# A change to a kernel

A Trainium2 kernel in raw Bass. Each change is traced through the code before it is run; then its result is given, and at the end why.

## The inputs

From the reference program:

~~~python
D_MODEL = 1024
BATCH = 1
SEQ = 256
DEPTH = 2
N_HEADS_A = 8
HEAD_DIM_A = 64
KV_LATENT = 256
IDX_HEADS = 8
IDX_DIM = 64
TOPK_MAX = 256
Q_BLOCK = 128
SSM_D_INNER = 1024
SSM_HEADS = 16
SSM_HEAD_DIM = SSM_D_INNER // SSM_HEADS
SSM_GROUPS = 2
SSM_STATE = 128
SSM_CONV = 4
SSM_CHUNK = 128
SC_WIDTH = D_MODEL
SC_CONV = 3
D_FF = -(-8 * D_MODEL // (3 * 256)) * 256
EPS = 1e-6
A_SIZES = (N_HEADS_A * HEAD_DIM_A, KV_LATENT, IDX_HEADS * IDX_DIM, IDX_DIM, IDX_HEADS)
B_SIZES = (SSM_D_INNER, SSM_D_INNER + 2 * SSM_GROUPS * SSM_STATE, SSM_HEADS)
D_IN_EVEN = sum(A_SIZES) + sum(B_SIZES)
D_OUT_EVEN = N_HEADS_A * HEAD_DIM_A + SSM_D_INNER
DEPTH_2 = 1
NORM_EPS = 1e-6
HG_HEADS = 4
HG_KDIM = 128
HG_VDIM = 128
HG_CHUNK = 64
HG_WIDTH = HG_HEADS * HG_KDIM
ATT_GROUPS = ((128, 1), (512, 4), (2048, 16))
ATT_N_GROUPS = 3
ATT_HEADS_PER_GROUP = 4
ATT_HEAD_DIM = 64
ATT_BLOCK = 128
ATT_WIDTH = ATT_N_GROUPS * ATT_HEADS_PER_GROUP * ATT_HEAD_DIM
PEER_HEADS = 8
def setup_inputs(seed=0):
    out = dict(first_inputs(seed))
    for name, value in second_inputs(seed + 1).items():
        if name != "x":
            out[name + "_2"] = value
    return out
def setup_inputs(seed=0):
    import zlib
    import numpy as np
    out = dict(_drawn_inputs(seed))
    spreads = {}
    factors = {'l0_kv_norm': 4.246,
     'l1_ffn_norm': 2.712,
     'norm1_g_2': 2.761,
     'hg_norm_g_2': 13.186,
     'hg_lb_logits_2': 43.493,
     'q_norm_g_2': 6.319,
     'k_norm_g_2': 25.147,
     'norm2_g_2': 24.288}
    for name, (base, spread) in spreads.items():
        noise = np.random.default_rng([zlib.crc32(name.encode()), seed]).standard_normal(out[name].shape)
        drawn = base * np.exp(spread * noise) if base else spread * noise
        out[name] = __import__('jax').numpy.asarray(drawn.astype(out[name].dtype))
    for name, factor in factors.items():
        out[name] = (out[name] * factor).astype(out[name].dtype)
    return out
~~~

## The kernel

This version passes the check below. Parts that the changes do not touch are left out, as marked.

~~~python
from contextlib import ExitStack
import concourse.bass as bass
import numpy as np
from concourse import mybir
ALU = mybir.AluOpType
ACT = mybir.ActivationFunctionType
AX = mybir.AxisListType
F32 = mybir.dt.float32
F32R = mybir.dt.float32r
U32 = mybir.dt.uint32
P = 128
S = 256
NT = S // P
D = 1024
# ... lines 15 to 17 left out
EPS = 1e-6
# ... lines 19 to 22 left out
AHEAD = 2
H_A, DH_A, KV = 8, 64, 256
# ... lines 25 to 30 left out
DH_B = 64
# ... lines 32 to 149 left out
    for name, bank, iters in bank_turns():
# ... lines 151 to 155 left out
TURNS = count_turns()
def build(nc, stream, x, vec, row, row2, small_w, kv_w, br_w, key_w, out):
# ... lines 158 to 162 left out
    with ctx:
        ring = sb("ring", [P, SLOTS, UNIT])
        X = sb("X", [P, NT, D])
        XN = sb("XN", [P, NT, D])
# ... lines 167 to 170 left out
        ident = sb("ident", [P, P])
# ... lines 172 to 181 left out
        stat = sb("stat", [P, 8])
        gstat = sb("gstat", [P, 16])
# ... lines 184 to 190 left out
        ARENA = NKEYS * S
# ... lines 192 to 224 left out
        final_gain = arena[:, ARENA - D:ARENA]
# ... lines 226 to 232 left out
        HT = b.take(4 * S)
# ... lines 234 to 240 left out
        RN = b.take(12 * S)
# ... lines 242 to 282 left out
        halves_used = sem("halves_used")
# ... lines 284 to 290 left out
        def ev(name):
            if name not in events:
                events[name] = sem(name)
            return events[name]
        def number(phase, e, i=0, k=1, more=0):
            p = PHASES[phase]
            return k * (p.first + e) + more if isinstance(i, int) and i == 0 else \
                i * (k * p.units) + (k * (p.first + e) + more)
        def slot(phase, e):
            return (PHASES[phase].first + e) % SLOTS
        def turn_of(phase, e, i=0, more=0):
# ... lines 302 to 304 left out
        def unit_in(phase, e, i=0):
            return loaded[slot(phase, e)], turn_of(phase, e, i, 1) * 16
# ... lines 307 to 310 left out
        def unit_used(phase, e, i=0):
            return halves_used, number(phase, e, i, 2, 2)
        def half_slot(phase, e, k):
            return (2 * (PHASES[phase].first + e) + k) % HSLOTS
        def before_turn(name, i=0):
            bank, n, _ = TURNS[name]
            return bank_free[bank], i + n
        def fills(name):
            return bank_full[TURNS[name][0]], 1
        def full(name, i=0):
            bank, _, n = TURNS[name]
# ... lines 322 to 324 left out
        def read_out(name, i=0):
            bank, n, _ = TURNS[name]
            return bank_free[bank], i + (n + 1)
        def bank(name):
            return psum[TURNS[name][0]]
# ... lines 330 to 346 left out
        def over_chunks(eng, name, chunks, m, up, body, chain=None, per=0, second=None):
# ... lines 348 to 370 left out
        def _(sp):
            for t in range(NT):
                sp.dma_start(X[:, t, :], x[t * P:(t + 1) * P, :]).then_inc(ev("x_loaded"), 16)
# ... lines 374 to 389 left out
            for t in range(NT):
                sp.dma_start(out[t * P:(t + 1) * P, :], X[:, t, :]).then_inc(stored, 16)
            sp.wait_ge(stored, 16 * NT)
        @block.gpsimd
        def _(pool):
            chain = Chain(pool, pool_chain)
            pool.dma_start(rows[:], row.partition_broadcast(P)).then_inc(ev("rows_loaded"), 16)
            pool.dma_start(final_gain, row2.partition_broadcast(P)).then_inc(ev("final_gain_loaded"), 16)
# ... lines 398 to 422 left out
            for p in PHASES.values():
# ... lines 424 to 439 left out
                if p.name == "l2_token":
                    pool.wait_ge(ev("x_final"), NT)
                    pool.dma_start(keys, key_w).then_inc(ev("keys_loaded"), 16)
                if p.name == "l2_gates":
# ... lines 444 to 446 left out
        def _(pe):
            mm = nc.tensor.matmul
            def transposes(name, blocks):
                pe.wait_ge(*before_turn(name))
                for q, v in enumerate(blocks):
# ... lines 452 to 461 stand in the diff
                for n, (a, b) in enumerate(((w[0], x[0]), (w[1], x[0]), (w[0], x[1]))):
                    if swap:
                        a, b = b, a
# ... lines 465 to 469 left out
            def feature(dst, phase, e, i=0):
                for half in range(2):
                    pe.wait_ge(*half_split(phase, e, i, half))
                    for c in range(4):
                        k = 4 * half + c
                        last = passes(dst, weights(phase, e, half, slice(c * P, (c + 1) * P)),
                                      (h_hi[:, k, :], h_lo[:, k, :]), k == 0, k == KC - 1)
                    last.then_inc(halves_used, 1)
            def token(names, phase, e):
                for name in names:
                    pe.wait_ge(*before_turn(name))
                for u in range(2):
                    for half in range(2):
# ... lines 483 to 490 left out
                        last.then_inc(halves_used, 1)
            def rows_product(n, phase, e, lhs, first, final, i=0):
                for h in range(2):
# ... lines 494 to 498 left out
                    last.then_inc(halves_used, 1)
            def chunk_of_h(k):
                return h_hi[:, k, :], h_lo[:, k, :]
            def attention(name, n, logits, values):
                for i in range(n + 2):
                    if i < n:
                        for bk, parts in enumerate(logits(i)):
                            pe.wait_ge(*before_turn(f"{name}_s{i}_{bk}"))
                            for q, k, at, w in parts:
                                last = mm(bank(f"{name}_s{i}_{bk}")[:, at:at + w], q, k, start=True, stop=True)
                            last.then_inc(*fills(f"{name}_s{i}_{bk}"))
                    if 1 <= i <= n:
                        lg, _, v = values(i - 1)
# ... lines 512 to 515 left out
                    if i >= 2:
                        _, pt, v = values(i - 2)
                        pe.wait_ge(*before_turn(f"{name}_o{i - 2}"))
                        for bk in range((len(v) + 3) // 4):
                            pe.wait_ge(*read_out(f"{name}_pT{i - 2}_{bk}"))
# ... lines 521 to 523 left out
                        last.then_inc(*fills(f"{name}_o{i - 2}"))
            def mixer0():
# ... lines 526 to 532 left out
                last.then_inc(*fills("small"))
# ... lines 534 to 540 left out
                for t, heads, name in INDEX_BANKS:
                    pe.wait_ge(*before_turn(name))
# ... lines 543 to 547 left out
                    last.then_inc(*fills(name))
                pe.wait_ge(ev("latents"), NT)
                transposes("cT", [CN[:, t, cc * P:(cc + 1) * P] for cc in range(2) for t in range(NT)])
                with pe.Fori(0, 2) as i:
                    for p in range(4):
                        pe.wait_ge(*before_turn(f"feat{p}", i))
                        for e in range(2):
                            feature(bank(f"feat{p}")[:, e * S:(e + 1) * S], "l0_feature", 2 * p + e, i)
                for k in range(4):
                    pe.wait_ge(*before_turn(f"z_{k}"))
# ... lines 558 to 561 left out
                for m in range(4):
                    if m % 2 == 0:
                        pe.wait_ge(*before_turn(f"KT{m // 2}"))
# ... lines 565 to 568 left out
                    if m % 2:
                        last.then_inc(*fills(f"KT{m // 2}"))
                for t in range(NT):
                    pe.wait_ge(*before_turn(f"V{t}"))
# ... lines 573 to 575 left out
                    last.then_inc(*fills(f"V{t}"))
# ... lines 577 to 598 left out
                pe.wait_ge(*before_turn("cb"))
# ... lines 600 to 603 left out
                last.then_inc(*fills("cb"))
                pe.wait_ge(ev("a_ready"), 1)
                pe.wait_ge(*before_turn("acs"))
# ... lines 607 to 609 left out
                mm(bank("acs")[:, 32:48], ones[:], dts[:, 64:80], start=True, stop=True).then_inc(*fills("acs"))
                pe.wait_ge(ev("xe_ready"), 1)
                pe.wait_ge(*read_out("BT"))
                for g in range(2):
                    pe.wait_ge(*before_turn(f"st{g}"))
                    mm(bank(f"st{g}")[:], BT[:, g * P:(g + 1) * P], XE[:, g * 512:(g + 1) * 512],
                       start=True, stop=True).then_inc(*fills(f"st{g}"))
                for i in range(9):
                    if i < 8:
                        t, q = i // 4, i % 4
                        pe.wait_ge(*before_turn(f"ab{i}"))
# ... lines 621 to 624 left out
                        last.then_inc(*fills(f"ab{i}"))
                    if i >= 1:
                        t, q = (i - 1) // 4, (i - 1) % 4
                        name = f"yd{(i - 1) // 2}"
                        if q % 2 == 0:
                            pe.wait_ge(*before_turn(name))
# ... lines 631 to 639 left out
                for g in range(2):
                    pe.wait_ge(*before_turn(f"yo{g}"))
                    mm(bank(f"yo{g}")[:], CV[:, 10 + g, P:2 * P], PREV[:, g, :], start=True,
                       stop=True).then_inc(*fills(f"yo{g}"))
# ... lines 644 to 687 left out
            def short_conv():
                def up(phase, e, q, turn, i):
                    pe.wait_ge(*before_turn(f"sc_up{q}", turn))
                    pe.wait_ge(*before_turn(f"sc_gate{q}", turn))
# ... lines 692 to 699 left out
            def mixer2():
                for k in range(4):
                    pe.wait_ge(*before_turn(f"tok_{k}"))
# ... lines 703 to 705 left out
                with pe.Fori(0, 3) as i:
                    for p in range(4):
                        pe.wait_ge(*before_turn(f"mix{p}", i))
                        for e in range(2):
                            feature(bank(f"mix{p}")[:, e * S:(e + 1) * S], "l2_mix", 2 * p + e, i)
                with pe.Fori(0, 2) as i:
                    for p in range(4):
                        pe.wait_ge(*before_turn(f"gates{p}", i))
# ... lines 714 to 716 left out
                for t in range(NT):
                    pe.wait_ge(*before_turn(f"same{t}"))
# ... lines 719 to 723 left out
                    last.then_inc(*fills(f"same{t}"))
# ... lines 725 to 728 left out
                for j in range(2):
                    pe.wait_ge(*before_turn(f"A{j}"))
# ... lines 731 to 734 left out
                    last.then_inc(*fills(f"A{j}"))
# ... lines 736 to 740 left out
                for n in range(3):
                    pe.wait_ge(*before_turn(f"kv{n}"))
# ... lines 743 to 746 left out
                    last.then_inc(*fills(f"kv{n}"))
# ... lines 748 to 750 left out
                for j in range(2):
                    pe.wait_ge(*before_turn(f"ho{j}"))
# ... lines 753 to 764 left out
                    last.then_inc(*fills(f"ho{j}"))
                for j in range(2):
                    pe.wait_ge(*read_out(f"ho{j}"))
                    pe.wait_ge(*before_turn(f"hss{j}"))
                    mm(bank(f"hss{j}")[:], ones[:], HT[:, j * 512:(j + 1) * 512], start=True,
                       stop=True).then_inc(*fills(f"hss{j}"))
                pe.wait_ge(ev("qk_sq"), 1)
                for j in range(6):
                    pe.wait_ge(*before_turn(f"nss{j}"))
                    mm(bank(f"nss{j}")[:], block64[:], RN[:, j * 512:(j + 1) * 512], start=True,
                       stop=True).then_inc(*fills(f"nss{j}"))
# ... lines 776 to 795 left out
                for j in range(4):
                    pe.wait_ge(*before_turn(f"bra{j}"))
# ... lines 798 to 802 left out
                    last.then_inc(*fills(f"bra{j}"))
                    pe.wait_ge(*before_turn(f"brb{j}"))
# ... lines 805 to 809 left out
                    last.then_inc(*fills(f"brb{j}"))
                pe.wait_ge(ev("merged"), 4)
                for k in range(4):
                    pe.wait_ge(*before_turn(f"acc5_{k}"))
                for k in range(8):
                    rows_product("acc5", "l2_out", k, chunk_of_h(k), k == 0, k == 7)
            def experts():
                with pe.Fori(0, 2) as i:
                    for q in range(2):
                        pe.wait_ge(*before_turn(f"pq{q}", i))
# ... lines 820 to 824 left out
                for j in range(8):
                    t, h0, half = j // 4, 4 * (j % 4 // 2), slice(64 * (j % 2), 64 * (j % 2) + 64)
                    pe.wait_ge(*before_turn(f"ps{j}"))
# ... lines 828 to 831 left out
                    last.then_inc(*fills(f"ps{j}"))
                for phase, at in (("peer_early0", 0), ("peer_early1", PHASES["peer_early0"].iters)):
                    with pe.Fori(0, PHASES[phase].iters) as i:
                        for q in range(4):
                            pe.wait_ge(*before_turn(f"early{q}", i + at))
                            feature(bank(f"early{q}")[:, 0:S], phase, q, i)
                for t in range(NT):
                    pe.wait_ge(ev("chosen"), t + 1)
                    pe.wait_ge(*before_turn(f"sel{t}"))
                    transposes(f"sel{t}", [SEL[:, t, w, :] for w in range(3)])
                with pe.Fori(0, G_ITERS) as i:
                    for g in range(GROUPS_OF_4):
                        name, turn = f"G{g % 2}", i * (GROUPS_OF_4 // 2) + g // 2
                        pe.wait_ge(*before_turn(name, turn))
# ... lines 846 to 849 left out
                        last.then_inc(*fills(name))
                def up(phase, e, q, turn, i):
                    pe.wait_ge(*before_turn(f"peer_up{q}", turn))
# ... lines 853 to 873 left out
            norm(6, 6)
            experts()
        @block.scalar
# ... lines 877 to 899 stand in the diff
                if gain:
                    for j in range(4):
                        act.wait_ge(*full(f"hT{n}_{j}"))
                        A(h_hi[:, 2 * j, :], bank(f"hT{n}_{j}")[:, 0:S], ACT.Copy, scale=vcol(gain, 2 * j))
                        A(h_hi[:, 2 * j + 1, :], bank(f"hT{n}_{j}")[:, S:2 * S], ACT.Copy,
                          scale=vcol(gain, 2 * j + 1)).then_inc(ev("h_high"), 1)
            def attention(name, lg, pt, widths):
                n = len(widths)
                for i in range(n + 1):
                    if i < n:
                        act.wait_ge(ev(f"{name}_max"), i + 1)
                        A(lg[:, i % 2, 0:widths[i]], lg[:, i % 2, 0:widths[i]], ACT.Exp, bias=att[:, i % 4:i % 4 + 1],
                          accum_out=att[:, 4 + i % 4:5 + i % 4]).then_inc(ev(f"{name}_weights"), 1)
                    if i >= 1:
                        w = widths[i - 1]
                        for bk in range((w + 511) // 512):
                            act.wait_ge(*full(f"{name}_pT{i - 1}_{bk}"))
                            w1 = min(512, w - 512 * bk)
                            A(pt[:, (i - 1) % 2, 512 * bk:512 * bk + w1], bank(f"{name}_pT{i - 1}_{bk}")[:, 0:w1],
# ... lines 919 to 930 stand in the diff
                follow("l0_index", 6)
                for t in range(NT):
                    act.wait_ge(*read_out(f"ckv{t}"))
                    A(RL[:, t * 256:(t + 1) * 256], CN[:, t, :], ACT.Square,
                      accum_out=gstat[:, t:t + 1]).then_inc(ev("latent_ssq"), 1)
                act.wait_ge(ev("latent_ms"), 1)
                A(gstat[:, 4:6], gstat[:, 2:4], ACT.Sqrt).then_inc(ev("latent_rms"), 1)
                for j in range(6):
                    if j == 0:
                        act.wait_ge(ev("latent_ssq"), NT)
                    act.wait_ge(*full(f"il{j}"))
                    A(RL[:, j * 512:(j + 1) * 512], bank(f"il{j}")[:], ACT.Relu).then_inc(*frees(f"il{j}"))
                act.wait_ge(*full("cT"))
                A(CT.rearrange("p c t -> p (c t)"), bank("cT")[:], ACT.Copy).then_inc(*frees("cT"))
                act.wait_ge(ev("rows_loaded"), 16)
                A(dts[:, 32:48], row_of("A_log"), ACT.Exp).then_inc(ev("exp_A"), 1)
                act.wait_ge(ev("dt_abs"), 1)
                chain(A(dts[:, 192:224], dts[:, 160:192], ACT.Exp, scale=-1.0))
                A(dts[:, 224:256], dts[:, 192:224], ACT.Ln, bias=ones[:, 0:1]).then_inc(ev("dt_log"), 1)
# ... lines 950 to 959 stand in the diff
                    act.wait_ge(*unit_used("l0_z", KC - 1))
                    A(Z[:, k // 2, (k % 2) * 512:(k % 2 + 1) * 512], bank(f"z_{k}")[:],
                      ACT.Silu).then_inc(*frees(f"z_{k}"))
# ... lines 963 to 969 left out
                for cc in range(12):
                    act.wait_ge(ev("conv"), cc + 1)
                    A(CV[:, cc, :], CV[:, cc, :], ACT.Silu).then_inc(ev("conv_silu"), 1)
# ... lines 973 to 984 left out
                A(dts[:, 144:160], dts[:, 112:128], ACT.Exp)
                A(dts[:, 160:176], dts[:, 176:192], ACT.Exp).then_inc(ev("acs_exp"), 1)
# ... lines 987 to 989 left out
                for i in range(8):
                    act.wait_ge(*read_out(f"ab{i}"))
                    A(DEC[:, i % 2, :], DEC[:, i % 2, :], ACT.Exp).then_inc(ev("decay_exp"), 1)
                for n in range(4):
                    t, h = n // 2, n % 2
                    act.wait_ge(ev("y_gated"), n + 1)
                    A(XT[:, t, h * 512:(h + 1) * 512], XN[:, t, h * 512:(h + 1) * 512], ACT.Square,
                      accum_out=gstat[:, n:n + 1]).then_inc(ev("y_ssq"), 1)
                act.wait_ge(ev("y_ms"), 1)
                A(gstat[:, 8:12], gstat[:, 4:8], ACT.Sqrt).then_inc(ev("y_rms"), 1)
                for j in range(4):
                    if j == 2:
                        for e in range(4):
                            follow("l0_out", e)
                        act.wait_ge(*unit_used("l0_out", 3))
                    act.wait_ge(*full(f"yT{j}"))
                    for c in range(2):
                        ins = A(h_hi[:, (4 + 2 * j + c) % 8, :], bank(f"yT{j}")[:, c * S:(c + 1) * S], ACT.Copy,
                                scale=vcol("ssm_norm", 2 * j + c))
                    ins.then_inc(ev("yT_high"), 1)
                for e in range(4, 12):
                    follow("l0_out", e)
# ... lines 1012 to 1030 stand in the diff
                    follow("l2_token", k)
                for k in range(4):
                    act.wait_ge(*unit_used("l2_token", KC - 1))
                    A(VT[:, k // 2, (k % 2) * 512:(k % 2 + 1) * 512], bank(f"tok_{k}")[:],
                      ACT.Copy).then_inc(*frees(f"tok_{k}"))
                    if k == 1:
                        follow("l2_token", KC)
                act.wait_ge(*unit_used("l2_token", KC + 1))
                for t in range(NT):
                    A(VT[:, t, 1024:1280], bank(f"tok{4 + t}")[:, 0:256], ACT.Copy).then_inc(*frees(f"tok{4 + t}"))
                follow("l2_token", KC + 1)
# ... lines 1042 to 1058 stand in the diff
                A(RN.rearrange("p (c t) -> p c t", t=S), F2[:, 12:24, :], ACT.Square).then_inc(ev("qk_sq"), 1)
                act.wait_ge(ev("lb_diff"), 1)
                A(lbt[:, 8:16], lbt[:, 0:8], ACT.Exp).then_inc(ev("lb_exp"), 1)
                act.wait_ge(ev("hg_f"), 1)
                A(HG.rearrange("p (h t) -> p h t", h=4), F2[:, 0:4, :], ACT.Ln).then_inc(ev("hg_log"), 1)
                act.wait_ge(ev("hg_sums"), 1)
                A(HT, HS, ACT.Exp)
                A(YA, HS, ACT.Exp, scale=-1.0)
                A(lbt[:, 32:48], HS.rearrange("p (n c) -> p n c", c=HG_C)[:, :, HG_C - 1], ACT.Exp)
                A(HQ, HG, ACT.Exp).then_inc(ev("hg_exp"), 1)
# ... lines 1069 to 1073 left out
                for j in range(2):
                    act.wait_ge(*full(f"ho{j}"))
                    A(HT[:, j * 512:(j + 1) * 512], bank(f"ho{j}")[:], ACT.Square)
# ... lines 1077 to 1088 stand in the diff
                for e in range(8):
                    follow("l2_out", e)
            def experts():
# ... lines 1092 to 1101 stand in the diff
                    A(PS[:, j // 4, h0:h0 + 4, j % 2, :], bank(f"ps{j}")[:].rearrange("p (h c) -> p h c", c=NKEYS),
                      ACT.Copy).then_inc(*frees(f"ps{j}"))
# ... lines 1104 to 1113 stand in the diff
                            A(TS[:, t, :, :], TS[:, t, :, :], ACT.Exp).then_inc(ev("top_exp"), 1)
                for t in range(NT):
                    act.wait_ge(*full(f"sel{t}"))
# ... lines 1117 to 1125 left out
                        A(GE[:, g % 2, :, :], bank(name)[:].rearrange("p (t k) -> p t k", t=4)[:, :, GATED:NKEYS],
                          ACT.Copy).then_inc(*frees(name))
                with act.Fori(0, EARLY // 4) as i:
# ... lines 1129 to 1137 stand in the diff
            act.wait_ge(ev("consts_made"), 1)
            for e in range(AHEAD):
                round_unit("l0_index", e)
# ... lines 1141 to 1152 left out
            experts()
        @block.vector
        def _(dve):
            V = nc.vector
            chain = Chain(dve, vector_chain)
            def norm(n, gain, nth):
                dve.wait_ge(ev("ssq"), NT * (n + 1))
# ... lines 1160 to 1173 stand in the diff
                        ins = V.scalar_tensor_tensor(h_lo[:, 2 * j + c, :], bank(f"hT{n}_{j}")[:, c * S:(c + 1) * S],
                                                     vcol(gain, 2 * j + c), h_hi[:, 2 * j + c, :].bitcast(F32),
# ... lines 1176 to 1184 stand in the diff
            def attention(name, lg, widths, parts, output):
                n = len(widths)
                for i in range(n + 2):
                    if i < n:
                        if i >= 2:
                            dve.wait_ge(*full(f"{name}_pT{i - 2}_{(widths[i - 2] + 511) // 512 - 1}"))
                        for bk, (at, w, mask) in enumerate(parts(i)):
                            dve.wait_ge(*full(f"{name}_s{i}_{bk}"))
                            V.scalar_tensor_tensor(lg[:, i % 2, at:at + w], bank(f"{name}_s{i}_{bk}")[:, 0:w], 0.125,
                                                   mask, ALU.mult, ALU.add).then_inc(*frees(f"{name}_s{i}_{bk}"))
                        for bk in range(len(parts(i))):
                            dve.wait_ge(*read_out(f"{name}_s{i}_{bk}"))
                        V.tensor_reduce(att[:, i % 4:i % 4 + 1], lg[:, i % 2, 0:widths[i]], AX.X, ALU.max,
                                        negate=True).then_inc(ev(f"{name}_max"), 1)
                    if i >= 2:
                        k = (i - 2) % 4
                        dve.wait_ge(ev(f"{name}_weights"), i - 1)
                        chain(V.reciprocal(att[:, 8 + k:9 + k], att[:, 4 + k:5 + k]))
# ... lines 1203 to 1205 left out
            def mixer0():
# ... lines 1207 to 1211 left out
                u = dts[:, 96:128].rearrange("p (n h) -> p n h", n=NT)
                chain(V.tensor_tensor(u, small[:, :, H_A:NSMALL],
                                      row_of("dt_bias").unsqueeze(1).broadcast_to([P, NT, SSM_H]), ALU.add))
# ... lines 1215 to 1221 stand in the diff
                    V.scalar_tensor_tensor(CN[:, t, :], CN[:, t, :], gstat[:, 6 + t:7 + t], row_of("kv_norm"),
                                           ALU.mult, ALU.mult).then_inc(ev("latents"), 1)
                for t in range(NT):
                    w = (t + 1) * P
                    for h in range(H_A):
                        j, n = next((b, heads.index(h)) for b, (t1, heads, _) in enumerate(INDEX_BANKS)
# ... lines 1228 to 1232 left out
                        else:
                            chain(V.scalar_tensor_tensor(SC[:, t, 0:w], v, small[:, t, h:h + 1], SC[:, t, 0:w],
                                                         ALU.mult, ALU.add))
                    lo = slice(P, 2 * P) if t == 0 else slice(0, 2 * P)
                    chain(V.tensor_tensor(SC[:, t, 0:w], SC[:, t, 0:w], lower[:, lo], ALU.add))
# ... lines 1238 to 1241 left out
                    chain(V.tensor_tensor(MB[:, t, 0:w], MB[:, t, 0:w], lowerm[:, lo], ALU.add))
# ... lines 1243 to 1251 left out
                for cc in range(12):
# ... lines 1253 to 1257 left out
                    V.scalar_tensor_tensor(o[:, 3:S], v[:, 0:S - 3], vcol("xbc_w", cc * 4), o[:, 3:S],
                                           ALU.mult, ALU.add).then_inc(ev("conv"), 1)
# ... lines 1260 to 1302 left out
                for n in range(4):
                    t, h = n // 2, n % 2
                    cols = slice(h * 512, (h + 1) * 512)
                    y = XN[:, t, cols]
                    chain(V.tensor_tensor(hd(y), hd(XT[:, t, cols]), spread(row_of("D")[:, h * 8:(h + 1) * 8], 8), ALU.mult))
                    dve.wait_ge(ev("yd_part"), 2 * (n + 1))
                    V.tensor_tensor(y, y, bank(f"yd{n}")[:], ALU.add).then_inc(*frees(f"yd{n}"))
                    dve.wait_ge(*read_out(f"yd{n}"))
                    if t == 1:
# ... lines 1312 to 1316 left out
                        chain(V.tensor_tensor(y, y, XD[:, 1, cols], ALU.add))
                    if n == 0:
                        for q in range(4):
                            dve.wait_ge(*read_out(f"z_{q}"))
                    V.tensor_tensor(y, y, Z[:, t, cols], ALU.mult).then_inc(ev("y_gated"), 1)
                dve.wait_ge(ev("y_ssq"), 4)
                V.tensor_scalar(gstat[:, 4:8], gstat[:, 0:4], 1.0 / 512, EPS, ALU.mult, ALU.add).then_inc(ev("y_ms"), 1)
                dve.wait_ge(ev("y_rms"), 1)
                chain(V.reciprocal(gstat[:, 12:16], gstat[:, 8:12]))
                for n in range(4):
                    y = XN[:, n // 2, (n % 2) * 512:(n % 2 + 1) * 512]
                    V.tensor_scalar(y, y, gstat[:, 12 + n:13 + n], None, ALU.mult).then_inc(ev("y_ready"), 1)
                for j in range(4):
                    dve.wait_ge(ev("yT_high"), j + 1)
                    for c in range(2):
# ... lines 1332 to 1368 left out
            def mixer2():
# ... lines 1370 to 1389 left out
                V.tensor_scalar(HK.rearrange("p (h t) -> p h t", h=4), F2[:, 0:4, :], -1.0, 1.0, ALU.mult,
                                ALU.add).then_inc(ev("hg_f"), 1)
# ... lines 1392 to 1396 left out
                for t in range(NT):
# ... lines 1398 to 1401 left out
                    V.scalar_tensor_tensor(masks[:, at + w:at + 3 * w].rearrange("p (g s) -> p g s", g=2),
                                           bank(f"same{t}")[:, 0:2 * w].rearrange("p (g s) -> p g s", g=2), BIG,
                                           lowerm[:, lo].unsqueeze(1).broadcast_to([P, 2, w]), ALU.mult,
                                           ALU.add).then_inc(*frees(f"same{t}"))
                dve.wait_ge(ev("hg_exp"), 1)
                h4 = lambda v: v.rearrange("p (h t) -> p h t", h=HG_H)
                V.tensor_tensor(F2[:, 4:8, :], F2[:, 4:8, :], h4(HT), ALU.mult)
# ... lines 1409 to 1416 left out
                for n in (1, 2):
                    dve.wait_ge(*read_out(f"kv{n - 1}"))
                    dve.wait_ge(*full(f"kv{n}"))
                    for h in range(HG_H):
                        cols = slice(h * P, (h + 1) * P)
                        ins = V.scalar_tensor_tensor(ST[:, n, cols], ST[:, n - 1, cols],
# ... lines 1423 to 1441 stand in the diff
                    t = i % 2
                    w, at = (t + 1) * P, t * GROUPS * P
                    if t == 0:
# ... lines 1445 to 1448 left out
                for j in range(4):
                    c2 = slice(2 * j, 2 * j + 2)
# ... lines 1451 to 1464 left out
            def experts():
# ... lines 1466 to 1531 left out
                with dve.Fori(0, EARLY // 4) as i:
                    chain.enter(i, 4)
                    for q in range(4):
                        dve.wait_ge(*unit_used("peer_late", q - 2, i))
# ... lines 1536 to 1631 left out
~~~

## The check

Each version is built for the chip and then run in the instruction-level simulator with its race detector on. The run must end, and the outputs must be finite and agree with the reference within bounds. A version can fail by a data race, a semaphore race, a deadlock, NaN or inf, wrong values, a read of memory that it has not written, or a refusal by the build. The simulator fills memory that was never written with NaN and refuses most reads of bytes that still belong to an earlier tile.

## Change 1, to the kernel above

~~~diff
--- before.py
+++ after.py
@@ -452,10 +452,17 @@
                     last = nc.tensor.transpose(bank(name)[:, q * P:(q + 1) * P], v, ident[:])
                 last.then_inc(*fills(name))
             def norm(n, nth):
-                pe.wait_ge(ev("xn"), NT * nth)
-                for j in range(4):
-                    transposes(f"hT{n}_{j}", [XN[:, t, cc * P:(cc + 1) * P] for cc in (2 * j, 2 * j + 1)
-                                              for t in range(NT)])
+                for t in range(NT):
+                    pe.wait_ge(ev("xn"), NT * (nth - 1) + t + 1)
+                    for j in range(4):
+                        if t == 0:
+                            pe.wait_ge(*before_turn(f"hT{n}_{j}"))
+                        for c in range(2):
+                            cc = 2 * j + c
+                            last = nc.tensor.transpose(bank(f"hT{n}_{j}")[:, c * S + t * P:c * S + (t + 1) * P],
+                                                       XN[:, t, cc * P:(cc + 1) * P], ident[:])
+                        if t == NT - 1:
+                            last.then_inc(*fills(f"hT{n}_{j}"))
                 for j in range(4):
                     pe.wait_ge(*read_out(f"hT{n}_{j}"))
             def passes(dst, w, x, start, stop, swap=False):
@@ -877,23 +884,24 @@
         def _(act):
             A = nc.scalar.activation
             chain = Chain(act, scalar_chain)
-            def round_unit(phase, e, i=0):
-                act.wait_ge(*unit_in(phase, e, i))
-                for k in range(2):
+            def round_unit(phase, e, i=0, halves=(0, 1)):
+                if 0 in halves:
+                    act.wait_ge(*unit_in(phase, e, i))
+                for k in halves:
                     if not isinstance(i, int) or 2 * (PHASES[phase].first + e) + k >= HSLOTS:
                         act.wait_ge(halves_used, number(phase, e, i, 2, k + 1 - HSLOTS))
                     A(w_hi[:, half_slot(phase, e, k), :], ring[:, slot(phase, e), k * HALF:(k + 1) * HALF],
                       ACT.Copy).then_inc(rounded, 1)
-            def follow(phase, e, i=0):
+            def follow(phase, e, i=0, halves=(0, 1)):
                 if PHASES[phase].first + e + AHEAD < NUNITS:
-                    round_unit(phase, e + AHEAD, i)
+                    round_unit(phase, e + AHEAD, i, halves)
             def norm(n, gain, nth):
-                if n:
+                for t in range(NT):
                     if n == 5:
-                        act.wait_ge(ev("x_final"), NT)
-                    else:
-                        act.wait_ge(*read_out(f"acc{min(n - 1, 5)}_3"))
-                for t in range(NT):
+                        act.wait_ge(ev("x_final"), t + 1)
+                    elif n:
+                        act.wait_ge(*read_out(f"acc{min(n - 1, 5)}_{2 * t}"))
+                        act.wait_ge(*read_out(f"acc{min(n - 1, 5)}_{2 * t + 1}"))
                     A(XN[:, t, :], X[:, t, :], ACT.Square, accum_out=stat[:, t:t + 1]).then_inc(ev("ssq"), 1)
                 act.wait_ge(ev("mean_sq"), n + 1)
                 A(stat[:, 4:6], stat[:, 2:4], ACT.Sqrt).then_inc(ev("rms"), 1)
@@ -919,12 +927,13 @@
                               ACT.Copy).then_inc(*frees(f"{name}_pT{i - 1}_{bk}"))
             def mixer0():
                 for unit in range(6):
+                    follow("l0_index", unit, 0, (0,))
                     if unit in (1, 3, 4):
                         e, w = unit // 2, 1 + unit % 2
                         act.wait_ge(*unit_used("l0_index", unit))
                         A(F0[:, 2 * e:2 * e + w, :], bank(f"idx{e}")[:, 0:w * S].rearrange("p (c t) -> p c t", t=S),
                           ACT.Copy).then_inc(*frees(f"idx{e}"))
-                    follow("l0_index", unit)
+                    follow("l0_index", unit, 0, (1,))
                 act.wait_ge(*unit_used("l0_index", 6))
                 for t in range(NT):
                     A(CN[:, t, :], bank(f"ckv{t}")[:, 0:256], ACT.Copy).then_inc(*frees(f"ckv{t}"))
@@ -950,10 +959,11 @@
                 with act.Fori(0, 2) as i:
                     for p in range(4):
                         follow("l0_feature", 2 * p, i)
+                        follow("l0_feature", 2 * p + 1, i, (0,))
                         act.wait_ge(*unit_used("l0_feature", 2 * p + 1, i))
                         A(F0[:, bass.ds(i * 8 + (5 + 2 * p), 2), :],
                           bank(f"feat{p}")[:].rearrange("p (c t) -> p c t", t=S), ACT.Copy).then_inc(*frees(f"feat{p}"))
-                        follow("l0_feature", 2 * p + 1, i)
+                        follow("l0_feature", 2 * p + 1, i, (1,))
                 for k in range(KC):
                     follow("l0_z", k)
                 for k in range(4):
@@ -1012,19 +1022,22 @@
             def ffn(name):
                 def body(phase, e, q, turn, i, j):
                     follow(phase, e, i)
+                    follow(phase, e + 1, i, (0,))
                     act.wait_ge(*unit_used(phase, e + 1, i))
                     A(SG[:, q % 2, :], bank(f"{name}_up{q}")[:, 0:S], ACT.Silu).then_inc(ev(f"{name}_silu"), 1)
-                    follow(phase, e + 1, i)
+                    follow(phase, e + 1, i, (1,))
                 over_chunks(act, name, FC, 4, 2, body, second=follow)
             def short_conv():
                 def body(phase, e, q, turn, i, j):
                     follow(phase, e, i)
+                    follow(phase, e + 1, i, (0,))
                     act.wait_ge(*unit_used(phase, e + 1, i))
                     A(SCG[:, q, 0, :], bank(f"sc_up{q}")[:, 0:S], ACT.Copy).then_inc(ev("sc_c"), 1)
-                    follow(phase, e + 1, i)
+                    follow(phase, e + 1, i, (1,))
+                    follow(phase, e + 2, i, (0,))
                     act.wait_ge(*unit_used(phase, e + 2, i))
                     A(SCG[:, q, 1, :], bank(f"sc_gate{q}")[:, 0:S], ACT.Copy).then_inc(*frees(f"sc_gate{q}"))
-                    follow(phase, e + 2, i)
+                    follow(phase, e + 2, i, (1,))
                 over_chunks(act, "sc", KC, 2, 3, body, second=follow)
             def mixer2():
                 for k in range(KC):
@@ -1042,17 +1055,19 @@
                 with act.Fori(0, 3) as i:
                     for p in range(4):
                         follow("l2_mix", 2 * p, i)
+                        follow("l2_mix", 2 * p + 1, i, (0,))
                         act.wait_ge(*unit_used("l2_mix", 2 * p + 1, i))
                         A(F2[:, bass.ds(i * 8 + 2 * p, 2), :], bank(f"mix{p}")[:].rearrange("p (c t) -> p c t", t=S),
                           ACT.Copy).then_inc(*frees(f"mix{p}"))
-                        follow("l2_mix", 2 * p + 1, i)
+                        follow("l2_mix", 2 * p + 1, i, (1,))
                 with act.Fori(0, 2) as i:
                     for p in range(4):
                         follow("l2_gates", 2 * p, i)
+                        follow("l2_gates", 2 * p + 1, i, (0,))
                         act.wait_ge(*unit_used("l2_gates", 2 * p + 1, i))
                         A(F2[:, bass.ds(i * 8 + (24 + 2 * p), 2), :],
                           bank(f"gates{p}")[:].rearrange("p (c t) -> p c t", t=S), ACT.Sigmoid).then_inc(*frees(f"gates{p}"))
-                        follow("l2_gates", 2 * p + 1, i)
+                        follow("l2_gates", 2 * p + 1, i, (1,))
                 for p in range(4):
                     act.wait_ge(*read_out(f"mix{p}", 2))
                 A(F2[:, 0:8, :], F2[:, 0:8, :], ACT.Sigmoid).then_inc(ev("hg_sig"), 1)
@@ -1077,12 +1092,18 @@
                     A(HG[:, j * 512:(j + 1) * 512], bank(f"ho{j}")[:], ACT.Copy).then_inc(*frees(f"ho{j}"))
                 for j in range(2):
                     act.wait_ge(*full(f"hss{j}"))
-                    A(HT[:, j * 512:(j + 1) * 512], bank(f"hss{j}")[:], ACT.Sqrt, scale=1.0 / 128,
+                    A(HT[:, j * 512:(j + 1) * 512], bank(f"hss{j}")[:], ACT.Ln, scale=1.0 / 128,
                       bias=epst[:]).then_inc(*frees(f"hss{j}"))
                 for j in range(6):
                     act.wait_ge(*full(f"nss{j}"))
-                    A(RN[:, j * 512:(j + 1) * 512], bank(f"nss{j}")[:], ACT.Sqrt, scale=1.0 / DH_B,
+                    A(RN[:, j * 512:(j + 1) * 512], bank(f"nss{j}")[:], ACT.Ln, scale=1.0 / DH_B,
                       bias=epst[:]).then_inc(*frees(f"nss{j}"))
+                act.wait_ge(*read_out("hss1"))
+                A(HT, HT, ACT.Exp, scale=-0.5).then_inc(ev("hg_rms"), 1)
+                act.wait_ge(*read_out("nss5"))
+                for n in range(2):
+                    A(RN[:, n * 6 * S:(n + 1) * 6 * S], RN[:, n * 6 * S:(n + 1) * 6 * S], ACT.Exp,
+                      scale=-0.5).then_inc(ev("qk_rms"), 1)
                 attention("dil", LG1, PT1, DIL_WIDTHS)
                 act.wait_ge(*full("ybT"))
                 A(YBT.rearrange("p c t -> p (c t)"), bank("ybT")[:], ACT.Copy).then_inc(*frees("ybT"))
@@ -1092,10 +1113,11 @@
                 with act.Fori(0, 2) as i:
                     for q in range(2):
                         follow("peer_q", 2 * q, i)
+                        follow("peer_q", 2 * q + 1, i, (0,))
                         act.wait_ge(*unit_used("peer_q", 2 * q + 1, i))
                         A(QP[:, bass.ds(i * 4 + 2 * q, 2), :], bank(f"pq{q}")[:].rearrange("p (c t) -> p c t", t=S),
                           ACT.Copy).then_inc(*frees(f"pq{q}"))
-                        follow("peer_q", 2 * q + 1, i)
+                        follow("peer_q", 2 * q + 1, i, (1,))
                 for j in range(8):
                     act.wait_ge(*full(f"ps{j}"))
                     h0 = 4 * (j % 4 // 2)
@@ -1104,10 +1126,11 @@
                 for phase, at in (("peer_early0", GATED), ("peer_early1", GATED + 4 * PHASES["peer_early0"].iters)):
                     with act.Fori(0, PHASES[phase].iters) as i:
                         for q in range(4):
+                            follow(phase, q, i, (0,))
                             act.wait_ge(*unit_used(phase, q, i))
                             A(G[:, bass.ds(i * 4 + (at + q), 1), :].rearrange("p i t -> p (i t)"),
                               bank(f"early{q}")[:, 0:S], ACT.Gelu).then_inc(*frees(f"early{q}"))
-                            follow(phase, q, i)
+                            follow(phase, q, i, (1,))
                     if phase == "peer_early0":
                         for t in range(NT):
                             act.wait_ge(ev("top_diff"), t + 1)
@@ -1129,9 +1152,10 @@
                     for q in range(4):
                         follow("peer_late", q, i)
                 def body(phase, e, q, turn, i, j):
+                    follow(phase, e, i, (0,))
                     act.wait_ge(*unit_used(phase, e, i))
                     A(SG[:, q % 2, :], bank(f"peer_up{q}")[:, 0:S], ACT.Gelu).then_inc(*frees(f"peer_up{q}"))
-                    follow(phase, e, i)
+                    follow(phase, e, i, (1,))
                 over_chunks(act, "peer", GATED, 4, 1, body, second=follow)
             act.wait_ge(ev("x_loaded"), 16 * NT)
             act.wait_ge(ev("vecs_loaded"), 16)
@@ -1160,14 +1184,17 @@
                 V.tensor_scalar(stat[:, 2:4], stat[:, 0:2], 1.0 / D, EPS, ALU.mult, ALU.add).then_inc(ev("mean_sq"), 1)
                 dve.wait_ge(ev("rms"), n + 1)
                 chain(V.reciprocal(stat[:, 6:8], stat[:, 4:6]))
-                if gain is None:
-                    dve.wait_ge(ev("final_gain_loaded"), 16)
-                    for t in range(NT):
+                for t in range(NT):
+                    if gain is None:
+                        if t == 0:
+                            dve.wait_ge(ev("final_gain_loaded"), 16)
                         V.scalar_tensor_tensor(X[:, t, :], X[:, t, :], stat[:, 6 + t:7 + t], final_gain,
                                                ALU.mult, ALU.mult).then_inc(ev("x_final"), 1)
+                    else:
+                        V.tensor_scalar(XN[:, t, :], X[:, t, :], stat[:, 6 + t:7 + t], None,
+                                        ALU.mult).then_inc(ev("xn"), 1)
+                if gain is None:
                     return
-                for t in range(NT):
-                    V.tensor_scalar(XN[:, t, :], X[:, t, :], stat[:, 6 + t:7 + t], None, ALU.mult).then_inc(ev("xn"), 1)
                 for j in range(4):
                     dve.wait_ge(ev("h_high"), 4 * (nth - 1) + j + 1)
                     for c in range(2):
@@ -1176,9 +1203,9 @@
                                                      ALU.mult, ALU.subtract)
                     ins.then_inc(*frees(f"hT{n}_{j}"))
             def add_to_residual(n, phase, e):
-                dve.wait_ge(*unit_used(phase, e))
-                for t in range(NT):
-                    for h in range(2):
+                for h in range(2):
+                    dve.wait_ge(halves_used, number(phase, e, 0, 2, h + 1))
+                    for t in range(NT):
                         cols = slice(h * 512, (h + 1) * 512)
                         V.tensor_tensor(X[:, t, cols], X[:, t, cols], bank(f"acc{n}_{2 * t + h}")[:],
                                         ALU.add).then_inc(*frees(f"acc{n}_{2 * t + h}"))
@@ -1215,7 +1242,8 @@
                 chain(V.tensor_scalar(dts[:, 128:160], dts[:, 96:128], -1.0, None, ALU.mult))
                 V.tensor_tensor(dts[:, 160:192], dts[:, 96:128], dts[:, 128:160], ALU.max).then_inc(ev("dt_abs"), 1)
                 dve.wait_ge(ev("latent_ssq"), NT)
-                V.tensor_scalar(gstat[:, 2:4], gstat[:, 0:2], 1.0 / KV, EPS, ALU.mult, ALU.add).then_inc(ev("latent_ms"), 1)
+                V.tensor_scalar(gstat[:, 2:4], gstat[:, 0:2], 1.0 / KV, EPS, ALU.mult,
+                                ALU.add).then_inc(ev("latent_ms"), 1)
                 dve.wait_ge(ev("latent_rms"), 1)
                 chain(V.reciprocal(gstat[:, 6:8], gstat[:, 4:6]))
                 for t in range(NT):
@@ -1423,19 +1451,15 @@
                                                      lbt[:, 32 + 4 * h + n:33 + 4 * h + n], bank(f"kv{n}")[:, cols],
                                                      ALU.mult, ALU.add)
                     ins.then_inc(*frees(f"kv{n}"))
-                for j in range(2):
-                    dve.wait_ge(*read_out(f"hss{j}"))
-                chain(V.reciprocal(HT, HT))
+                dve.wait_ge(ev("hg_rms"), 1)
                 chain(V.tensor_tensor(HG, HG, HT, ALU.mult))
                 dve.wait_ge(ev("og_silu"), 1)
                 V.scalar_tensor_tensor(h4(YA), h4(HG), vcol("hg_norm"), F2[:, 8:12, :], ALU.mult,
                                        ALU.mult).then_inc(ev("ya_ready"), 1)
-                for j in range(6):
-                    dve.wait_ge(*read_out(f"nss{j}"))
-                chain(V.reciprocal(RN, RN))
                 rn = RN.rearrange("p (c t) -> p c t", t=S)
                 for n, gain in enumerate(("q_norm", "k_norm")):
                     v = F2[:, 12 + 6 * n:18 + 6 * n, :]
+                    dve.wait_ge(ev("qk_rms"), n + 1)
                     V.scalar_tensor_tensor(v, v, vcol(gain), rn[:, 6 * n:6 * n + 6, :], ALU.mult,
                                            ALU.mult).then_inc(ev("qk_norm"), 1)
                 def parts(i):
~~~

### Trace

1. The diff, hunk by hunk.
   - PE `norm`: outer loop over t, waits on `xn` per t, transposes fill `hT{n}_0..3` in two passes.
   - ACT `round_unit`/`follow`: new `halves` argument; touches `w_hi`, `ring`, `rounded`, `halves_used`.
   - ACT `norm`: waits per t on `x_final` or on `acc.._{2t}` and `_{2t+1}`.
   - ACT `mixer0` (index, feature), `ffn`, `short_conv`, `mixer2` (mix, gates), `experts` (peer_q, early, the `body` of the `"peer"` `over_chunks`): half 0 of a follow moves ahead of the `unit_used` wait.
   - ACT `mixer2`: Sqrt on `hss`/`nss` becomes Ln, then Exp with scale -0.5 on HT and RN; new events `hg_rms`, `qk_rms`.
   - DVE `norm`: the gain branch moves inside the t loop.
   - DVE `add_to_residual`: h becomes the outer loop, with a wait per half.
   - DVE `latent_ms`: line wrap only.
   - DVE `mixer2`: reciprocals and `read_out` waits replaced by the two new events.

2. PE norm addressing. Old block order was q = 0..3 for (2j,t0), (2j,t1), (2j+1,t0), (2j+1,t1), at columns 0, 128, 256, 384. The new address `c * S + t * P` gives (c0,t0)=0, (c0,t1)=128, (c1,t0)=256, (c1,t1)=384. Same placement, all within 512 fp32. `fills` fires on the last t=1 transpose. The Trainium skill's PSUM page says a first write clears bits but not data, and these transposes only overwrite, so the t=1 pass leaves the t=0 columns intact.

3. PE norm counts. nth=1: waits are 1 and 2. nth=4: 7 and 8. nth=6: 11 and 12, where the old wait was 12. DVE does `.then_inc(ev("xn"), 1)` in t order. While PE reads XN[:,0,:], DVE writes XN[:,1,:]; these are disjoint.

4. Can `before_turn` now deadlock? PE claims hT_0 to hT_3 before filling any. If two of the four shared a bank, the second claim would need DVE's `frees(f"hT{n}_{j}")`, which needs a fill that has not happened. The body of `bank_turns` is left out. The old loop, too, filled four names and only afterwards waited for `read_out` of all four. The names appear meant as four separate banks, but no printed line proves it. This stays a residual risk.

5. Residual add. `unit_used` is number(...,2,2) = 2(first+e)+2; the new waits are 2(first+e)+1 and +2. In `rows_product`, `for h in range(2)` ends with one `halves_used` increment per h. A half of a unit is 512 columns, as `feature` slices four chunks of 128 from it, so half h fills the 512 output columns of acc_{h} and acc_{2+h}, for both t. Lines 494 to 498 are left out, so this rests on the widths. DVE then reads acc_0 and acc_2 while PE writes acc_1 and acc_3. Each acc is 512 fp32, one whole bank, and all four accumulate at once, so they are distinct banks and there is no collision.

6. ACT norm against that order. DVE now frees acc_0, acc_2, acc_1, acc_3. For t=0, ACT waits acc_0 and acc_1: both halves of X[:,0,:] are final, and DVE is writing at most X[:,1,512:1024]. For t=1 it waits acc_2 and acc_3. Is XN[:,0,:] safe to overwrite? Having acc_1 read out implies PE finished its last half and, completing in order, every earlier read of XN. `min(n-1,5)` for n=6 gives acc5, as before. acc_3 is still last, so an unseen consumer waiting on it still sees all the adds.

7. n=5. ACT waits `x_final` 1, then reads X[:,0,:] and writes XN[:,0,:] and stat[:,0]. DVE may be scaling X[:,1,:] with stat[:,7]. Disjoint. DVE's earlier read of stat[:,0:2] finished before `mean_sq`, which ACT already met in norm 4. stat[:,4:6] is rewritten only after `mean_sq` reaches 6, which DVE issues later. Pool's wait on NT is untouched. The DVE gain branch still waits `final_gain_loaded` at t=0 and returns afterwards.

8. Half follows: order of `rounded`. Feature, p=0: unit 2 both halves, unit 3 half 0, copy, unit 3 half 1. In `short_conv`: e both, e+1 half 0, half 1, e+2 half 0, half 1. In the index loop and peer loops each unit gives 0 then 1. Increments keep the sequence of halves, so the consumer's count still names the same half. Half 1 skips `unit_in`, but ACT waited for it at half 0 of the same unit.

9. Half follows: deadlock. Before waiting unit_used(u) = 2u+2, ACT waits for halves_used >= 2(u+2)+1-HSLOTS. Were HSLOTS as small as 4, that would be 2u+1, still below 2u+2; any larger HSLOTS asks less. So this wait never asks more of PE than the next one does. The added `unit_in` for u+2 needs the ring slot of u+2-SLOTS released; with two or more slots that is unit u or earlier, already rounded by ACT. Loader lines 374 to 389 are left out; no printed wait there depends on the delayed PSUM copy. At u=0 of the first phase no halves wait applies while 2(0+2)+k is below HSLOTS. The last units are guarded by `< NUNITS`, with the same e for both halves.

10. Half follows: overwrite. `w_hi` half 0 is written only after its own last use is counted, the same formula with k=0. No early write arises.

11. Ln and Exp values. Old: 1/sqrt(s/128+eps). New: exp(-0.5·ln(s/128+eps)), equal mathematically; s is a sum of squares and eps = 1e-6 keeps the argument positive. HT: Ln of j=0 and j=1, then `act.wait_ge(*read_out("hss1"))` before the Exp in place. The ScalarE queue is strict FIFO, and the wait on the last Ln's own completion increment also stands after hss0's. RN: nss5 is the last of the six Lns; Exp covers 0..1535 and 1536..3071, and 12·256=3072 matches.

12. Who still reads HT and RN? PE's `mm(bank(f"hss{j}")[:], ones[:], HT[...])` and the nss ones are done once `full` of each has been met. DVE's HG read: ACT's copies into HG come before `hg_rms`. DVE waits hg_rms 1, then qk_rms 1 and 2, before each use, and the gains still multiply. The deleted reciprocals are covered by the -0.5.

13. Could the delayed `hg_rms` close a cycle? ACT issues it after all nss Lns, which need PE's nss matmuls. Those wait `qk_sq` (ACT, earlier) and banks. Between the old hss wait and nss wait DVE freed no bank, only issued `ya_ready`, for which PE does not wait before nss in the printed lines. `og_silu` sits in ACT lines not printed. No cycle shows.

14. Accuracy. Ln error enters halved and absolute, of order 1e-6 in fp32; the Trainium skill gives exp errors up to 165 ULP on silicon, about 2e-5. A flipped expert choice downstream is possible but unlikely.

15. Weighing. No printed line gives a race, a cycle or wrong data. The riskiest new access is ACT's and DVE's split handling of X at the residual, closed by the per-t `read_out` pair and the `halves_used` h+1 wait. The residual risks are the hidden bank map for hT and the Ln/Exp rounding. The forecast is a pass.

Verdict before the run: it passes the check (chance of passing: 86 in 100).

### Result

The version passed the check.

## Why change 1 passed

A near version produced NaN or inf:

~~~text
NonfiniteError: dt.float32@arena_set+15872:[[32768, 128], [1, 1024]]_acted has 69 nonfinite elements, 0.052642822265625%
~~~

From that version to this one:

~~~diff
--- before.py
+++ after.py
@@ -904,4 +904,6 @@
                         act.wait_ge(*read_out(f"acc{min(n - 1, 5)}_{2 * t + 1}"))
                     A(XN[:, t, :], X[:, t, :], ACT.Square, accum_out=stat[:, t:t + 1]).then_inc(ev("ssq"), 1)
+                act.wait_ge(ev("mean_sq"), n + 1)
+                A(stat[:, 4:6], stat[:, 2:4], ACT.Sqrt).then_inc(ev("rms"), 1)
                 if gain:
                     for j in range(4):
@@ -941,4 +943,6 @@
                     A(RL[:, t * 256:(t + 1) * 256], CN[:, t, :], ACT.Square,
                       accum_out=gstat[:, t:t + 1]).then_inc(ev("latent_ssq"), 1)
+                act.wait_ge(ev("latent_ms"), 1)
+                A(gstat[:, 4:6], gstat[:, 2:4], ACT.Sqrt).then_inc(ev("latent_rms"), 1)
                 for j in range(6):
                     if j == 0:
@@ -1002,4 +1006,6 @@
                     A(XT[:, t, h * 512:(h + 1) * 512], XN[:, t, h * 512:(h + 1) * 512], ACT.Square,
                       accum_out=gstat[:, n:n + 1]).then_inc(ev("y_ssq"), 1)
+                act.wait_ge(ev("y_ms"), 1)
+                A(gstat[:, 8:12], gstat[:, 4:8], ACT.Sqrt).then_inc(ev("y_rms"), 1)
                 for j in range(4):
                     if j == 2:
@@ -1087,10 +1093,16 @@
                 for j in range(2):
                     act.wait_ge(*full(f"hss{j}"))
-                    A(HT[:, j * 512:(j + 1) * 512], bank(f"hss{j}")[:], ACT.Identity, scale=1.0 / 128,
+                    A(HT[:, j * 512:(j + 1) * 512], bank(f"hss{j}")[:], ACT.Ln, scale=1.0 / 128,
                       bias=epst[:]).then_inc(*frees(f"hss{j}"))
                 for j in range(6):
                     act.wait_ge(*full(f"nss{j}"))
-                    A(RN[:, j * 512:(j + 1) * 512], bank(f"nss{j}")[:], ACT.Identity, scale=1.0 / DH_B,
+                    A(RN[:, j * 512:(j + 1) * 512], bank(f"nss{j}")[:], ACT.Ln, scale=1.0 / DH_B,
                       bias=epst[:]).then_inc(*frees(f"nss{j}"))
+                act.wait_ge(*read_out("hss1"))
+                A(HT, HT, ACT.Exp, scale=-0.5).then_inc(ev("hg_rms"), 1)
+                act.wait_ge(*read_out("nss5"))
+                for n in range(2):
+                    A(RN[:, n * 6 * S:(n + 1) * 6 * S], RN[:, n * 6 * S:(n + 1) * 6 * S], ACT.Exp,
+                      scale=-0.5).then_inc(ev("qk_rms"), 1)
                 attention("dil", LG1, PT1, DIL_WIDTHS)
                 act.wait_ge(*full("ybT"))
@@ -1169,16 +1181,16 @@
             chain = Chain(dve, vector_chain)
             def norm(n, gain, nth):
-                for t in range(NT):
-                    dve.wait_ge(ev("ssq"), NT * n + t + 1)
-                    one = slice(t, t + 1)
-                    chain(V.tensor_scalar(stat[:, 2 + t:3 + t], stat[:, one], 1.0 / D, EPS, ALU.mult, ALU.add))
-                    chain(V.tensor_scalar(stat[:, 4 + t:5 + t], stat[:, 2 + t:3 + t], -0.5, None, ALU.mult))
+                dve.wait_ge(ev("ssq"), NT * (n + 1))
+                V.tensor_scalar(stat[:, 2:4], stat[:, 0:2], 1.0 / D, EPS, ALU.mult, ALU.add).then_inc(ev("mean_sq"), 1)
+                dve.wait_ge(ev("rms"), n + 1)
+                chain(V.reciprocal(stat[:, 6:8], stat[:, 4:6]))
+                for t in range(NT):
                     if gain is None:
                         if t == 0:
                             dve.wait_ge(ev("final_gain_loaded"), 16)
-                        V.scalar_tensor_tensor(X[:, t, :], X[:, t, :], stat[:, 4 + t:5 + t], final_gain,
+                        V.scalar_tensor_tensor(X[:, t, :], X[:, t, :], stat[:, 6 + t:7 + t], final_gain,
                                                ALU.mult, ALU.mult).then_inc(ev("x_final"), 1)
                     else:
-                        V.tensor_scalar(XN[:, t, :], X[:, t, :], stat[:, 4 + t:5 + t], None,
+                        V.tensor_scalar(XN[:, t, :], X[:, t, :], stat[:, 6 + t:7 + t], None,
                                         ALU.mult).then_inc(ev("xn"), 1)
                 if gain is None:
@@ -1231,6 +1243,8 @@
                 V.tensor_tensor(dts[:, 160:192], dts[:, 96:128], dts[:, 128:160], ALU.max).then_inc(ev("dt_abs"), 1)
                 dve.wait_ge(ev("latent_ssq"), NT)
-                chain(V.tensor_scalar(gstat[:, 2:4], gstat[:, 0:2], 1.0 / KV, EPS, ALU.mult, ALU.add))
-                chain(V.tensor_scalar(gstat[:, 6:8], gstat[:, 2:4], -0.5, None, ALU.mult))
+                V.tensor_scalar(gstat[:, 2:4], gstat[:, 0:2], 1.0 / KV, EPS, ALU.mult,
+                                ALU.add).then_inc(ev("latent_ms"), 1)
+                dve.wait_ge(ev("latent_rms"), 1)
+                chain(V.reciprocal(gstat[:, 6:8], gstat[:, 4:6]))
                 for t in range(NT):
                     V.scalar_tensor_tensor(CN[:, t, :], CN[:, t, :], gstat[:, 6 + t:7 + t], row_of("kv_norm"),
@@ -1335,6 +1349,7 @@
                     V.tensor_tensor(y, y, Z[:, t, cols], ALU.mult).then_inc(ev("y_gated"), 1)
                 dve.wait_ge(ev("y_ssq"), 4)
-                chain(V.tensor_scalar(gstat[:, 4:8], gstat[:, 0:4], 1.0 / 512, EPS, ALU.mult, ALU.add))
-                chain(V.tensor_scalar(gstat[:, 12:16], gstat[:, 4:8], -0.5, None, ALU.mult))
+                V.tensor_scalar(gstat[:, 4:8], gstat[:, 0:4], 1.0 / 512, EPS, ALU.mult, ALU.add).then_inc(ev("y_ms"), 1)
+                dve.wait_ge(ev("y_rms"), 1)
+                chain(V.reciprocal(gstat[:, 12:16], gstat[:, 8:12]))
                 for n in range(4):
                     y = XN[:, n // 2, (n % 2) * 512:(n % 2 + 1) * 512]
@@ -1437,17 +1452,13 @@
                                                      ALU.mult, ALU.add)
                     ins.then_inc(*frees(f"kv{n}"))
-                for j in range(2):
-                    dve.wait_ge(*read_out(f"hss{j}"))
-                chain(V.tensor_scalar(HT, HT, -0.5, None, ALU.mult))
+                dve.wait_ge(ev("hg_rms"), 1)
                 chain(V.tensor_tensor(HG, HG, HT, ALU.mult))
                 dve.wait_ge(ev("og_silu"), 1)
                 V.scalar_tensor_tensor(h4(YA), h4(HG), vcol("hg_norm"), F2[:, 8:12, :], ALU.mult,
                                        ALU.mult).then_inc(ev("ya_ready"), 1)
-                for j in range(6):
-                    dve.wait_ge(*read_out(f"nss{j}"))
-                chain(V.tensor_scalar(RN, RN, -0.5, None, ALU.mult))
                 rn = RN.rearrange("p (c t) -> p c t", t=S)
                 for n, gain in enumerate(("q_norm", "k_norm")):
                     v = F2[:, 12 + 6 * n:18 + 6 * n, :]
+                    dve.wait_ge(ev("qk_rms"), n + 1)
                     V.scalar_tensor_tensor(v, v, vcol(gain), rn[:, 6 * n:6 * n + 6, :], ALU.mult,
                                            ALU.mult).then_inc(ev("qk_norm"), 1)
~~~

The riskiest value change is the Sqrt and reciprocal on HT and RN becoming Ln and Exp. `ACT.Ln, scale=1.0 / 128` with `bias=epst[:]`, followed by `A(HT, HT, ACT.Exp, scale=-0.5)`, yields (s/128 + eps)^-0.5. RN does the same with `1.0 / DH_B`. The rule is arithmetic read from the code: -0.5 must multiply a logarithm and be followed by Exp. `hg_rms` and `qk_rms` then hold DVE until the result exists.

The near version keeps the -0.5 but has neither Ln nor Exp. It uses Identity on HT and RN, and multiplies the mean square itself by -0.5 in `norm`, the latent norm and the y norm. Each "norm" therefore multiplies by a negative number that grows with the signal.

The message reports an activation result 1024 wide with 69 nonfinite of 131072 elements. HT, YA, HG and HQ all have that width, so a likely place is the Exp of HS or of -HS, fed by badly scaled activations. The message names neither the instruction nor the layer. In this version `A(stat[:, 4:6], stat[:, 2:4], ACT.Sqrt)` and `V.reciprocal(stat[:, 6:8], stat[:, 4:6])` keep the main norms right.

On ordering, the residual split holds through `number(phase, e, 0, 2, h + 1)` on DVE and the two per-t `read_out` waits on ACT.

On a chip. No chip run of this version is shown, and a pass in the simulator leaves that open.

The trace in hindsight. The forecast was right. Step 11 decided the value question by writing out exp(-0.5·ln(s/128+eps)); steps 5 and 6 decided the residual split.

Step 7 is false in "The DVE gain branch still waits `final_gain_loaded`": that wait stands under `if gain is None:`, the branch without a gain column. The conclusion is unaffected.

Steps 4, 5, 9 and 13 rested partly on left-out lines: the bank map, the halves in `rows_product`, HSLOTS with the loader, and `og_silu`. The pass settles for the simulator that the four hT banks can be claimed together, that no cycle arises, and that the Ln/Exp rounding of step 14 stays inside the bounds. Accuracy on silicon was not run.

To carry over. When Sqrt and reciprocal are rewritten as a power through Ln and Exp, check every site for all three parts: Ln of the mean square, the factor -0.5, and the Exp before the first use.
